# A change to a kernel

A Trainium2 kernel in raw Bass. Each change is traced through the code before it is run; then its result is given, and at the end why.

## The inputs

From the reference program:

~~~python
D_MODEL = 1024
BATCH = 1
SEQ = 256
DEPTH = 2
N_META = 16
EPS = 1e-6
GATE_CLAMP = 1.0 - 1e-6
CONV_DIM = D_MODEL // 2
CONV_K = 31
MLA_HEADS = D_MODEL // 128
Q_RANK = D_MODEL // 4
KV_RANK = D_MODEL // 8
NOPE_DIM = 64
ROPE_DIM = 32
V_DIM = 64
QK_DIM = NOPE_DIM + ROPE_DIM
ROPE_BASE = 10000.0
Q_BLOCK = 128
HGRN_HEADS = D_MODEL // 256
HGRN_DK = 128
HGRN_DV = (D_MODEL // 2) // HGRN_HEADS
HGRN_CHUNK = 64
D_FF = 4 * D_MODEL
N_BRANCH = 3
SPLIT_SIZES = (
    2 * CONV_DIM,
    Q_RANK,
    KV_RANK,
    ROPE_DIM,
    HGRN_HEADS * HGRN_DK,
    HGRN_HEADS * HGRN_DK,
    HGRN_HEADS * HGRN_DV,
    HGRN_HEADS * HGRN_DV,
    N_BRANCH * D_MODEL,
)
SPLIT_POINTS = tuple(int(s) for s in np.cumsum(SPLIT_SIZES)[:-1])
N_IN = int(sum(SPLIT_SIZES))
DEEPNORM_ALPHA = (2.0 * DEPTH) ** 0.25
DEEPNORM_BETA = (8.0 * DEPTH) ** -0.25
LN_EPS = 1e-5
N_ATTN_HEADS = 8
REL_BUCKETS = 32
REL_MAX_DIST = 2048
A_HEADS = 8
A_HEAD_DIM = D_MODEL // 16
A_BLOCK = 128
def setup_inputs(seed=0):
    out = dict(first_inputs(seed))
    for name, value in second_inputs(seed + 1).items():
        if name != "x":
            out[name + "_2"] = value
    return out
def setup_inputs(seed=0):
    import zlib
    import numpy as np
    out = dict(_drawn_inputs(seed))
    spreads = {}
    factors = {'conv_ln_b': 4.386,
     'q_a_norm_g': 3.512,
     'q_norm_g': 3.492,
     'k_norm_g': 3.84,
     'rel_bias_2': 4.632,
     'ab_conv_2': 2.825,
     'ab_head_norm_2': 34.105,
     'c_gate_b_2': 8.0,
     'c_cmp_pos_2': 4.663,
     'moe_br_g_2': 7.07,
     'moe_br_e_2': 26.068}
    for name, (base, spread) in spreads.items():
        noise = np.random.default_rng([zlib.crc32(name.encode()), seed]).standard_normal(out[name].shape)
        drawn = base * np.exp(spread * noise) if base else spread * noise
        out[name] = jnp.asarray(drawn.astype(out[name].dtype))
    for name, factor in factors.items():
        out[name] = (out[name] * factor).astype(out[name].dtype)
    return out
~~~

## The kernel

This version passes the check below. Parts that the changes do not touch are left out, as marked.

~~~python
from contextlib import ExitStack
import numpy as np
import concourse.bass as bass
from concourse import mybir
F32 = mybir.dt.float32
F32R = mybir.dt.float32r
I32 = mybir.dt.int32
ALU = mybir.AluOpType
ACT = mybir.ActivationFunctionType
AX = mybir.AxisListType
D = 1024
KT = D // 128
# ... lines 13 to 15 left out
T = SEQ + N_META
TOK1 = [(0, 128), (128, 128), (256, T - 256)]
TP = 288
# ... lines 19 to 21 left out
HEADS = 8
# ... lines 23 to 36 left out
NEG = -1e30
# ... lines 38 to 57 left out
def weight_stream(i):
    out = []
    for l in range(DEPTH):
        w = i["w_in"][l]
        at = np.cumsum([0, 1024, 256, 128, 32, 512, 512, 512, 512, 3072])
        conv, cq, ckv, rope, hq, hf, hi, hg, gate = (w[:, at[j] : at[j + 1]] for j in range(9))
# ... lines 64 to 104 left out
    at, out = 0, {}
# ... lines 106 to 122 left out
        at, n = PARAMS[name]
# ... lines 124 to 149 left out
        at = PARAMS[f"rbias{l}"][0]
# ... lines 151 to 164 left out
        at, n = CONSTS[name]
# ... lines 166 to 185 left out
    put("eps", np.tile([EPS, LN_EPS], (128, 1)))
    put("rank", np.tile([4.0, 3.0, 2.0, 1.0], (128, 1)))
    return out
class Lane:
    def __init__(self, eng, step):
        self.eng, self.step, self.count = eng, step, {}
    def __call__(self, ins, sem=None):
        sem = sem or self.step
# ... lines 194 to 200 left out
        self.slot, self.turn, self.before, self.last = [], [], [], {}
# ... lines 202 to 208 left out
        before = self.last.get(slot)
# ... lines 210 to 221 left out
        self.splits, self.split, self.next, self.paused = splits, split, 0, False
# ... lines 223 to 236 left out
    def take(self, pe, key, bank=None):
# ... lines 238 to 241 left out
        assert key not in self.of, key
# ... lines 243 to 256 left out
    def await_read(self, eng, key):
        b, n = self.of[key]
        eng.wait_ge(self.free[b], n + 1)
def build_program(nc, stream, params, consts, x_in, out, scratch):
    n_chunks = stream.shape[0] // 128
    with ExitStack() as ctx:
        def sb(name, *shape, dtype=F32, stack=ctx):
            return stack.enter_context(nc.sbuf_tensor(name, [128, *shape], dtype))
        sems = {}
        def sem(name):
            if name not in sems:
                sems[name] = ctx.enter_context(nc.semaphore(name))
            return sems[name]
# ... lines 270 to 276 left out
        RS = sb("RS", TP)
        MU = sb("MU", TP)
        psum = ctx.enter_context(nc.psum_tensor("psum", [128, 8, 512], F32))
        SM = sb("SM", 264)
# ... lines 281 to 284 left out
        with ExitStack() as phase:
            MIX = sb("MIX", KT, T, stack=phase)
            GATE1 = sb("GATE1", KT, T, stack=phase)
            HN = sb("HN", KT, T, stack=phase)
            GATES = [sb("GATE0", KT, T, stack=phase), GATE1]
# ... lines 290 to 292 left out
        with ExitStack() as parts:
# ... lines 294 to 306 left out
            with ExitStack() as phase:
# ... lines 308 to 310 left out
                XG_HI, XG_LO = (sb(f"XG_{p}", KT, 384, dtype=F32R, stack=phase) for p in ("HI", "LO"))
# ... lines 312 to 326 left out
        def at_region(*shape):
            n = int(np.prod(shape))
            v = region[:, used[0] : used[0] + n]
            used[0] += n
            assert used[0] <= region.shape[1], (used[0], region.shape)
            if len(shape) == 2:
                return v.rearrange("p (a b) -> p a b", a=shape[0])
            if len(shape) == 3:
                return v.rearrange("p (a b c) -> p a b c", a=shape[0], b=shape[1])
            return v
        HC = at_region(4, T + CONV_K - 1)
        CO = at_region(4, T)
        HB = at_region(4, TP)
        HK = at_region(4, TP)
        HQ = at_region(4, TP)
        HG = at_region(4, T)
        HV = at_region(3, 512)
        HR = RS[:, :T]
        CQ = at_region(2, T)
        CKV = at_region(T)
        MV = HV
        KR = at_region(T)
        work = used[0]
        HKK = at_region(4, TP)
        HD = [at_region(1024 + 4 * 256) for _ in range(2)] + [SQ[:, : 1024 + 4 * 256]]
        HA = [at_region(TP + 96) for _ in range(2)]
        HAT = at_region(3, 4, TP)
        used[0] = work
        QH = at_region(HEADS, T)
        KH = at_region(HEADS, T)
        RSQ = at_region(HEADS, T)
        P2 = [at_region(3, T) for _ in range(2)] + [SQ[:, : 3 * T].rearrange("p (i t) -> p i t", i=3)]
        PT2 = [at_region(432) for _ in range(2)]
# ... lines 360 to 362 left out
        AQ = at_region(KT, 256)
        AK = at_region(KT, 256)
        AV = at_region(2, 512)
        BV = at_region(2, 512)
        BIN = at_region(8, 259)
        BC = at_region(8, 256)
        SBO = at_region(4, 256)
        YAB = at_region(KT, 256)
        ROWS = SQ[:, :2048].rearrange("p (r t) -> p r t", r=8)
        COLS = at_region(16)
        P = [GATES[1][:, :, :].rearrange("p k t -> p (k t)")[:, 512 * j : 512 * j + 512].rearrange("p (i t) -> p i t", i=2) for j in range(4)]
        P += [MIX[:, :, :].rearrange("p k t -> p (k t)")[:, 512 * j : 512 * j + 512].rearrange("p (i t) -> p i t", i=2) for j in range(2)]
        PT = [at_region(384) for _ in range(4)]
        PC = [SM[:, 130 + 32 * j : 162 + 32 * j].rearrange("p (i t) -> p i t", i=2) for j in range(3)]
        PCT = [at_region(256) for _ in range(2)]
# ... lines 378 to 384 stand in the diff
            return PAR[:rows, at : at + n]
        def cst(name, lo=0, n=None, rows=128):
            at, w = CONSTS[name]
            return CST[:rows, at + lo : at + lo + (w if n is None else n)]
        def ones(k, m):
            return cst("ones", 0, m, k)
        ident = lambda k: cst("ident", 0, k, k)
        HT = XT[:, :, N_META:T]
        LOGITS = SQ[:20, 2048:2304]
        banks = Banks(psum, [sem(f"bank_full{b}") for b in range(8)], [sem(f"bank_free{b}") for b in range(8)])
# ... lines 395 to 403 left out
        def _(pe):
# ... lines 405 to 408 left out
            def mm(dst, w, x, start=True, stop=True, done=None):
                if isinstance(w, tuple):
                    mm(dst, w[0], x[0], start, False)
                    mm(dst, w[0], x[1], False, False)
                    mm(dst, w[1], x[0], False, stop, done)
                    return
                ins = nc.tensor.matmul(dst, w, x, start=start, stop=stop, skip_group_check=True)
                if done is not None:
                    ins.then_inc(done, 1)
                    filled(done)
                elif state["release"]:
                    ins.then_inc(state["release"].pop(0), 1)
# ... lines 421 to 480 left out
            def start():
                dst, done = take("bucket_bias")
                mm(dst[:HEADS, :384], PAR[:BUCKETS, PARAMS["rel"][0] : PARAMS["rel"][0] + HEADS], cst("bucket", rows=BUCKETS), done=done)
# ... lines 484 to 522 left out
            def branch_out(l, b, c):
                src, name = ((CO, "conv_done"), (HO, "hgrn_done"), (OT, None))[b]
                ready = till(name, 4 * l) if name else lambda k: banks.await_read(pe, ("pv", l, k))
# ... lines 526 to 545 left out
            def hgrn_values(l):
                banks.await_read(pe, ("turned", l, NB - 1))
                banks.await_read(pe, ("hi", l, 2))
# ... lines 549 to 680 left out
            def turn_probs(key, ready, count, p):
                pe.wait_ge(sem(ready), count)
                dst, done = take(*key)
                for i, s, b in ((0, 0, 0), (1, 0, 128), (1, 1, 256)):
                    turn(dst[:, b : b + 128], p[:, i, 128 * s : 128 * s + 128], 128, done if s else None)
# ... lines 686 to 753 left out
                pe.wait_ge(sem("before"), l + 1)
# ... lines 755 to 826 left out
            def wide_down(l, e, c):
# ... lines 828 to 832 left out
                hi, lo = hidden_parts[e]
                for m in range(KT):
                    mm(total(l, m // 2)[0][:, 256 * (m % 2) : 256 * (m % 2) + 256], columns(w, 128 * m, 128), (hi[:, c, :], lo[:, c, :]),
# ... lines 836 to 882 left out
            def c_in():
                for j in range(4):
                    project(("c_src", j), x_parts if j else ht, 256, ready=(till("ln_done", KT), till("x_split", 3 * KT))[j] if j < 2 else None)
                for j in range(8):
                    project(("c_q", j), x_parts, 256)
                for j in range(4):
                    project(("c_k", j), x_parts, 256)
# ... lines 890 to 895 left out
                        mm(dst[:, :24], ht_tok(k, 128 * i, 128), PAR[:, at + 24 * k : at + 24 * k + 24], False, k == 7, done if k == 7 else None)
            def compress(s):
                pe.wait_ge(sem("blocks"), s + 1)
                dst, done = take("c_hidden", s)
                for c in range(8):
# ... lines 901 to 907 stand in the diff
                    pe.wait_ge(sem("c_gelu"), s + 1)
                    dst, done = take("c_hidden_turned", s)
                    for j in range(2):
                        turn(dst[:, 32 * j : 32 * j + 30], CHID[:30, 2 * s, 128 * j : 128 * j + 128], 30, done if j else None)
                    banks.await_read(pe, ("c_hidden_turned", s))
                    hid = CHID[:, 2 * s + 1, :]
                    for g in range(1 + s):
                        dst, done = take("c_cmp", s, g)
                        for j in range(2):
                            wt = w[:, 256 * s + 128 * j : 256 * s + 128 * j + 128]
                            if s == 0:
                                mm(dst[:, :30], wt, hid[:, 32 * j : 32 * j + 30], j == 0, j == 1, done if j else None)
# ... lines 920 to 941 stand in the diff
            def c_values(h):
                g = h // 4
                dst, done = take("c_pv", h)
                for b in range(2):
                    banks.await_read(pe, ("c_turned", h, b))
# ... lines 947 to 949 left out
                banks.await_read(pe, ("c_turned", h, 2))
                mm(dst[:, 0:256], VC[:15, g, :], PCT[h % 2][:15, :], False, True, done)
            steps = locals()
            for name, *args in SCHEDULE:
                if name in steps:
                    steps[name](*args)
                splits.marks["step", name, *args] = (len(splits.chunks), state["n"])
            splits.known = frozenset(splits.chunks)
            assert state["n"] == n_chunks, (state["n"], n_chunks)
        def bc(ap, shape):
            return ap.to_broadcast(shape)
# ... lines 961 to 965 left out
        def _(act):
# ... lines 967 to 972 left out
            follow = Follower(splits, split)
            def fn(dst, src, f, sem_=None, **kw):
                lane(nc.scalar.activation(dst, src, f, **kw), sem_)
            def fn_free(dst, src, f, key, **kw):
                nc.scalar.activation(dst, src, f, **kw).then_inc(banks.freed(key), 1)
                banks.await_read(act, key)
                follow(key)
            def wait_bank(*key):
                return banks.await_(act, key)
            def evacuate(key, dst, n=T, f=ACT.Copy, rows=128, **kw):
                fn_free(dst, wait_bank(*key)[:rows, :n], f, key, **kw)
            def root(key, dst, n, count, rows=128, eps=0):
                evacuate(key, dst, n, ACT.Sqrt, rows, scale=1.0 / count, bias=cst("eps", eps, 1, rows))
            def ready_root():
                fn(RS[:1, T : T + 1], cst("eps", 0, 1, 1), ACT.Sqrt)
            def start():
                act.wait_ge(sem("lower_bound_args"), 1)
                fn(ST[:, 8:16], ST[:, 8:16], ACT.Exp, sem("lower_bound_exps"))
# ... lines 991 to 994 left out
            def store_bias():
                banks.await_read(act, ("bucket_bias",))
                act.dma_start(scratch, MIX[:HEADS, 0:2, :].rearrange("p a b -> p (a b)")[:, :384]).then_inc(sem("bias_stored"), 16)
                act.wait_ge(sem("bias_stored"), 16)
            def norm(r):
                if r == 0:
                    act.wait_ge(sem("x_loaded"), 16)
                for k in range(KT):
# ... lines 1003 to 1006 left out
                    fn(SQ[:, T * k : T * k + T], XT[:, k, :], ACT.Square, sem("norm_squares"))
# ... lines 1008 to 1010 left out
                root(("norm", r), RS[:, :T], T, D)
            def conv_in(l):
                for j in range(4):
                    evacuate(("conv_g", l, j), MIX[:, j, :], f=ACT.Sigmoid)
            def hgrn_in(l):
# ... lines 1016 to 1021 left out
                for i, (_, n) in enumerate(TOK1):
                    evacuate(("hi", l, i), HV[:n, i, :], 512, ACT.Silu, n)
            def mla_in(l):
                for j in range(2):
                    src = wait_bank("cq", l, j)
                    fn(SQ[:, T * (4 + j) : T * (5 + j)], src[:, :T], ACT.Square, sem("latent_squares") if j else None)
                    fn_free(CQ[:, j, :], src[:, :T], ACT.Copy, ("cq", l, j))
                src = wait_bank("ckv", l)
                fn(SQ[:, T * 6 : T * 7], src[:, :T], ACT.Square, sem("latent_squares"))
# ... lines 1031 to 1039 left out
            def hgrn_gates(l):
                at = first_column(l)
                fn(GATES[1][:, :, at:], GATES[1][:, :, at:], ACT.Sigmoid, sem("hgrn_gates"))
            def conv_norm(l):
                act.wait_ge(sem("conv_centered"), l + 1)
                fn(SQ[:, : 4 * T], CO[:, :, :].rearrange("p k t -> p (k t)"), ACT.Square, sem("conv_squares"))
                root(("conv_var", l), RS[:, :T], T, 512)
                act.wait_ge(sem("conv_scaled"), l + 1)
                for j in range(4):
                    fn(CO[:, j, :], CO[:, j, :], ACT.Silu, sem("conv_done"),
                       scale=par(f"clng{l}")[:, j : j + 1], bias=par(f"clnb{l}")[:, j : j + 1])
            def hgrn_prep(l):
                act.wait_ge(sem("clamped"), l + 1)
                fn(HB[:, :, :T], HB[:, :, :T], ACT.Ln, sem("logs"), scale=-1.0, bias=1.0)
                act.wait_ge(sem("strip_args"), l + 1)
                fn(HKK[:, :, :], HKK[:, :, :], ACT.Exp, sem("strip_exps"))
            def hgrn_args(l, i):
                act.wait_ge(sem("clamped_args"), NB * l + i + 1)
                n = 1024 + 4 * SB * i
                fn(HD[i % 3][:, :n], HD[i % 3][:, :n], ACT.Exp, sem("decay_exps"))
# ... lines 1060 to 1063 left out
            def hgrn_values(l):
                for h in range(4):
                    evacuate(("ho", l, h), HO[:, h, :T])
                fn(SQ[:, : 4 * T].rearrange("p (h t) -> p h t", h=4), HO[:, :, :T], ACT.Square, sem("hgrn_squares"))
# ... lines 1068 to 1081 left out
            def head_squares(l, which):
# ... lines 1083 to 1085 left out
                fn(SQ[:QK, : HEADS * T], src, ACT.Square, sem("head_squares"))
            def key_rows(l):
                fn(KH[NOPE:QK, :, :], bc(KR[NOPE:QK, None, :], [ROPE, HEADS, T]), ACT.Copy)
            def turned_key_rows(l):
                act.wait_ge(sem("key_turned"), l + 1)
                fn(KH[NOPE:QK, :, :], bc(MU[NOPE:QK, None, :T], [ROPE, HEADS, T]), ACT.Copy, sem("keys_turned"))
# ... lines 1092 to 1096 left out
            def att_scores(l, h):
                act.wait_ge(sem("att_max"), HEADS * l + h + 1)
                s = 16 * (h % 3)
                for i, (lo, n) in enumerate(TOK1):
                    p = P2[h % 3][:n, i, : lo + n]
                    fn(p, p, ACT.Exp, sem("att_exps"), scale=QUERY_SCALE[:n, i, h : h + 1], bias=SM[:n, s + 4 + i : s + 5 + i], accum_out=SM[:n, s + 8 + i : s + 9 + i])
            def att_turn(l, h):
                src = wait_bank("att_turned", l, h)
                if h >= 2:
                    wait_bank("pv", l, h // 2 - 1)
# ... lines 1107 to 1138 left out
            def bo_gates():
                fn(SBO[:, :, :], SBO[:, :, :], ACT.Sigmoid, sem("bo_gates"))
            def b_gates():
                act.wait_ge(sem("forget_abs"), 1)
                fn(ROWS[:4, 5, :], ROWS[:4, 5, :], ACT.Exp, scale=-1.0)
                fn(ROWS[:4, 5, :], ROWS[:4, 5, :], ACT.Ln, sem("forget_logs"), bias=1.0)
            def gate_rows():
                banks.await_read(act, ("gate_cols",))
                floors = COLS[:, :].rearrange("p (i c) -> p i c", i=2)[:, :, 4:8]
                fn(floors, floors, ACT.Exp, sem("floors"))
            def b_conv():
                act.wait_ge(sem("b_convolved"), 1)
                fn(BC[:, :, :], BC[:, :, :], ACT.Silu, sem("b_silu"))
            def a_scores(h):
                act.wait_ge(sem("a_max"), h + 1)
                s = 32 + 16 * (h % 2)
                for i in range(2):
                    p = P[h % 2][:, i, : 128 * i + 128]
                    fn(p, p, ACT.Exp, sem("a_exps"), bias=SM[:, s + 4 + i : s + 5 + i], accum_out=SM[:, s + 8 + i : s + 9 + i])
# ... lines 1158 to 1166 left out
            def b_scores(h):
                if h == 0:
                    follow.paused = True
                    act.wait_ge(sem("floors"), 1)
                for i in range(2):
                    act.wait_ge(sem("b_masked"), 2 * h + i + 1)
                    p = P[2 + h % 2][:, i, : 128 * i + 128]
                    fn(p, p, ACT.Exp, sem("b_exps"), bias=COLS[:, 8 * i + h : 8 * i + h + 1])
# ... lines 1175 to 1178 left out
            def b_mean(g):
                act.wait_ge(sem("b_centered"), g + 1)
                fn(SQ[:, 512 * g : 512 * g + 512], YAB[:, 4 + 2 * g : 6 + 2 * g, :].rearrange("p h t -> p (h t)"), ACT.Square, sem("b_squares"))
                if g == 0:
                    ready_root()
            def b_root(g):
                root(("b_var", g), AQ[:, 2 * g : 2 * g + 2, :].rearrange("p h t -> p (h t)"), 512, 128, eps=1)
            def layer_norm(r):
                ready_root()
                for k in range(KT):
                    act.wait_ge(sem("ln_centered"), KT * r + k + 1)
                    fn(SQ[:, 256 * k : 256 * k + 256], HT[:, k, :], ACT.Square, sem("ln_squares"))
                root(("ln_var", r), RS[:, :256], 256, D, eps=1)
# ... lines 1192 to 1194 left out
                for k in range(KT):
                    act.wait_ge(sem("ln_scaled"), KT * r + k + 1)
                    fn(HT[:, k, :], HT[:, k, :], ACT.Identity, sem("ln_done"),
# ... lines 1198 to 1200 left out
            def x_high(tiles):
                for k in tiles:
                    fn(X_HI[:, k, :], HT[:, k, :], ACT.Copy, sem("x_hi"))
            def x_tok_high(l, i):
                for h in range(2):
                    fn(XK_HI[:, i, 512 * h : 512 * h + 512], wait_bank("x_tok", l, i, h), ACT.Copy, sem("x_tok_hi"))
            def abreast(l, *step):
                follow.to(min(splits.marks["step", step[0], l, *step[1:]][0] + SPLIT - 1, splits.first["moe", l, "last"] + 1))
            def moe_lead(l):
                first = lambda part, e, c=0: splits.first["moe", l, part, e, c]
                ahead = SPLIT - 1
                follow.to(first("gate", 0) + 2)
                x_tok_high(l, 0)
                follow.to(first("gate", 0) + 3)
                x_tok_high(l, 1)
                follow.to(first("gate", 0) + 5)
                for i in range(2):
                    act.wait_ge(sem("group_max"), l + 1)
                    s = RT[:, 56 + 4 * i : 60 + 4 * i]
                    fn(s, RT[:, 20 * i : 20 * i + 4], ACT.Exp, sem("group_exps"), bias=RT[:, 42 + i : 43 + i], accum_out=RT[:, 44 + i : 45 + i])
                act.wait_ge(sem("top_gap"), l + 1)
                fn(RT[:, 46:48], RT[:, 46:48], ACT.Exp, sem("top_exps"))
                follow.to(first("up", 0) + ahead)
                for q in range(2):
                    evacuate(("moe", l, "gate", 0, q), SGM[:, 2 * q : 2 * q + 2, :], 512, ACT.Silu)
                for k in range(KT):
                    follow.to(first("up" if k < 4 else "gate", k // 4, k % 4) + 1 + ahead)
                    if k == 4:
                        evacuate(("slots", l, 0), DT[:, 0:2, :], 512)
                        src = wait_bank("slots", l, 1)
                        fn(DT[:, 2, :], src[:, :256], ACT.Copy)
# ... lines 1232 to 1251 left out
            def rows_turn(l, e):
                abreast(l, "rows_turn", e)
                fn(HS_HI[:, :, :], wait_bank("moe", l, "turned", e)[:, :].rearrange("p (c n) -> p c n", c=4), ACT.Copy, sem("rows_hi"))
            def rows_down(l, e, c):
                if (e % GROUP, c) == (GROUP - 1, 3):
                    abreast(l, "rows_down", e, c)
                    s = e // GROUP - 1
                    for h in range(2):
                        src = wait_bank("moe", l, "rows", s, h)[:, :].rearrange("p (c n) -> p c n", c=4)
                        fn(slot_rows(XG_HI, s)[:, 4 * h : 4 * h + 4, :], src, ACT.Copy, sem("rows_out_hi"))
            def moe_done(l):
                follow.to(splits.first["moe", l, "last"] + 1)
                follow.ceilings.pop(0)
            def c_in():
                for j in range(4):
                    evacuate(("c_src", j), BIN[:, j, :256], 256)
                for j in range(8):
                    evacuate(("c_q", j), AQ[:, j, :], 256, scale=C_SCALE)
                for j in range(4):
                    evacuate(("c_k", j), AK[:, j, :], 256)
                follow(("c_v", "chunks"))
                for i in range(2):
                    evacuate(("c_v", i), AV[:, i, :], 512)
# ... lines 1275 to 1282 stand in the diff
                    fn_free(CHID[:, 2 * s + 1, :64].rearrange("p (j n) -> p j n", j=2)[:, :, :30], src, ACT.Copy, ("c_hidden_turned", s))
                    for g in range(1 + s):
                        if s == 0:
                            evacuate(("c_cmp", s, g), KC[:, :], 30)
# ... lines 1287 to 1311 stand in the diff
        @block.vector
        def _(dve):
            lane = Lane(dve, sem("vector_step"))
            def split(s, n):
                dve.wait_ge(split_hi, s + 1)
                lane(nc.vector.tensor_tensor(W_LO[:, s % SPLIT, :], ring_slot(n), W_HI[:, s % SPLIT, :].bitcast(F32), ALU.subtract), split_lo)
            follow = Follower(splits, split)
            def tt(dst, a, b, op, done=None):
                lane(nc.vector.tensor_tensor(dst, a, b, op), done)
            def ts(dst, a, s1, s2, op0, op1=None, done=None):
                ins = nc.vector.tensor_scalar(dst, a, s1, s2, op0) if op1 is None else nc.vector.tensor_scalar(dst, a, s1, s2, op0, op1)
                lane(ins, done)
# ... lines 1324 to 1327 left out
            def wait_bank(*key):
                return banks.await_(dve, key)
            def free(ins, *key):
                ins.then_inc(banks.freed(key), 1)
                banks.await_read(dve, key)
                follow(key)
            def split_tile(hi, lo, x, done):
                lane(nc.vector.tensor_copy(hi, x))
                tt(lo, x, hi.bitcast(F32), ALU.subtract, done)
# ... lines 1337 to 1339 left out
            def reciprocal_root(key, ap):
                banks.await_read(dve, key)
                lane(nc.vector.reciprocal(ap, ap))
# ... lines 1343 to 1346 left out
            def start():
                zeros()
                lane(nc.vector.memset(SM[:, :], 0.0))
# ... lines 1350 to 1358 left out
                lane(nc.vector.reciprocal(ST[:, 16:20], ST[:, 16:20]))
# ... lines 1360 to 1364 left out
                ts(ST[:, 0:8], ST[:, 20:28], -1.0, 1.0, ALU.mult, ALU.add)
                src = wait_bank("bucket_bias")
                flat = MIX[:HEADS, 0:2, :].rearrange("p a b -> p (a b)")[:, :384]
# ... lines 1368 to 1371 left out
            def bias():
                for g in range(4):
                    src = wait_bank("bias", g)[:, :].rearrange("p (h c) -> p h c", h=2)
                    mask = bc(cst("causal", 128, 256)[:, None, :], [128, 2, 256])
                    count = bc(cst("logcount")[:, None, :], [128, 2, 256])
                    tt(BIAS_C[:, 2 * g : 2 * g + 2, :], src, mask, ALU.add)
                    free(nc.vector.tensor_tensor(BIAS_A[:, 2 * g : 2 * g + 2, :], src, count, ALU.add), "bias", g)
            def norm(r):
# ... lines 1380 to 1382 left out
                reciprocal_root(("norm", r), RS[:, :T])
                g = par(f"norm{1 + r % 2}{r // 2}")
                for k in range(KT):
                    stt(HN[:, k, :], XT[:, k, :], g[:, k : k + 1], RS[:, :T], ALU.mult, ALU.mult, sem("normed"))
# ... lines 1387 to 1392 left out
            def conv_in(l):
                for j in range(4):
                    src = wait_bank("conv_a", l, j)
                    banks.await_read(dve, ("conv_g", l, j))
                    free(nc.vector.tensor_tensor(HC[:, j, CONV_K - 1 :], src[:, :T], MIX[:, j, :], ALU.mult), "conv_a", l, j)
            def conv_taps(l):
                for j in range(3):
                    for i in range(CONV_K):
                        x, w, b = tap(l, j, i)
                        if i == 0:
                            ts(CO[:, j, :], x, w, b, ALU.mult, ALU.add)
                        else:
                            stt(CO[:, j, :], x, w, CO[:, j, :], ALU.mult, ALU.add, sem(f"conv_out{j}") if i == CONV_K - 1 else None)
            def conv_norm(l):
                mean(("conv_mean", l), MU[:, :T], T, 512)
                tt(CO[:, :, :], CO[:, :, :], bc(MU[:, None, :T], [128, 4, T]), ALU.subtract, sem("conv_centered"))
                reciprocal_root(("conv_var", l), RS[:, :T])
                tt(CO[:, :, :], CO[:, :, :], bc(RS[:, None, :T], [128, 4, T]), ALU.mult, sem("conv_scaled"))
            def branch_out(l, b, c):
                at = first_column(l)
                gate_, mix = GATES[b % 2][:, :, at:], MIX[:, :, at:]
# ... lines 1414 to 1424 left out
            def hgrn_prep(l):
# ... lines 1426 to 1428 left out
                ts(HB[:, :, :T], HK[:, :, :T], CLAMP, None, ALU.min, done=sem("clamped"))
# ... lines 1430 to 1439 left out
                tt(k4, bc(s4[:, :, 0:1], [128, 4 * TP // SS, SS]), s4, ALU.subtract, sem("strip_args"))
# ... lines 1441 to 1443 left out
            def hgrn_clamp(l, i):
                dve.wait_ge(sem("decay_args"), NB * l + i + 1)
                ts(HD[i % 3][:, :1024], HD[i % 3][:, :1024], 0.0, None, ALU.min, done=sem("clamped_args"))
# ... lines 1447 to 1464 left out
            def hgrn_norm(l):
                banks.await_read(dve, ("hgrn_var", l))
                lane(nc.vector.reciprocal(HR[:4, :], HR[:4, :]), sem("row_roots"))
# ... lines 1468 to 1472 left out
            def mla_norm(l):
                reciprocal_root(("cq_var", l), RS[:, :T])
                for k in range(2):
                    stt(CQ[:, k, :], CQ[:, k, :], par(f"qa{l}")[:, k : k + 1], RS[:, :T], ALU.mult, ALU.mult, sem("latents") if k else None)
# ... lines 1477 to 1483 left out
            def hgrn_values(l):
# ... lines 1485 to 1489 left out
                tt(MU[r, :T], MU[r, :T], RS[r, :T], ALU.add, sem("key_turned"))
# ... lines 1491 to 1500 left out
            def head_recips(l):
                banks.await_read(dve, ("head_var", l, 1))
                lane(nc.vector.reciprocal(MU[:HEADS, :T], MU[:HEADS, :T]), sem("row_roots"))
                lane(nc.vector.reciprocal(HR[:HEADS, :], HR[:HEADS, :]), sem("row_roots"))
# ... lines 1505 to 1521 left out
            def att_scores(l, h):
# ... lines 1523 to 1530 left out
                tt(SM[:, s + 4 : s + 7], SM[:, s : s + 3], QUERY_MINUS[:, :, h], ALU.mult, sem("att_max"))
            def att_norm(l, h):
# ... lines 1533 to 1536 left out
                for i, (lo, n) in enumerate(TOK1):
                    p = P2[h % 3][:n, i, : lo + n]
                    ts(p, p, SM[:n, s + 12 + i : s + 13 + i], None, ALU.mult, done=sem("att_probs") if i == 2 else None)
# ... lines 1540 to 1555 left out
            def b_gates():
# ... lines 1557 to 1566 left out
                ts(ROWS[:4, 1:3, :], ROWS[:4, 1:3, :], -1.0, None, ALU.mult, done=sem("gate_rows"))
# ... lines 1568 to 1581 left out
            def b_conv():
                dve.wait_ge(sem("b_silu"), 1)
                ts(BC[:, 0:4, :], BC[:, 0:4, :], C_SCALE, None, ALU.mult, done=sem("bqk_ready"))
# ... lines 1585 to 1588 left out
            def a_scores(h):
# ... lines 1590 to 1597 left out
                ts(SM[:, s + 4 : s + 6], SM[:, s : s + 2], -1.0, None, ALU.mult, done=sem("a_max"))
            def a_norm(h):
# ... lines 1600 to 1602 left out
                for i in range(2):
                    p = P[h % 2][:, i, : 128 * i + 128]
                    ts(p, p, SM[:, s + 12 + i : s + 13 + i], None, ALU.mult, done=sem("a_probs") if i else None)
            def b_scores(h):
                if h == 0:
                    follow.paused = True
                for i in range(2):
# ... lines 1610 to 1613 left out
                    tt(P[2 + h % 2][:, i, :n], src[:, :n], cst("causal", 256 - 128 * i, n), ALU.add, sem("b_masked"))
                    free(nc.vector.memset(SM[:, 31:32], 0.0), "b_row", h, i)
            def b_norm_weights(h):
# ... lines 1617 to 1626 left out
                for i in range(2):
                    p = P[2 + h % 2][:, i, : 128 * i + 128]
                    ts(p, p, SM[:, s + i : s + i + 1], None, ALU.mult, done=sem("b_weights") if i else None)
# ... lines 1630 to 1660 left out
            def layer_norm(r):
# ... lines 1662 to 1669 left out
                ts(BEF[:, :], cst("causal", 256, 128), 0.0, None, ALU.is_lt, done=sem("before"))
# ... lines 1671 to 1678 left out
            def ln_scale(r, tiles):
                for k in tiles:
                    if r % 2 == 0 and k < KT - 1:
                        dve.wait_ge(sem("router_read"), (KT - 1) * (r // 2) + k + 1)
                    tt(HT[:, k, :], HT[:, k, :], RS[:, :256], ALU.mult, sem("ln_scaled"))
# ... lines 1684 to 1690 left out
            def router(l):
# ... lines 1692 to 1696 left out
                ts(RT[:, 42:44], RT[:, 40:42], -1.0, None, ALU.mult, done=sem("group_max"))
# ... lines 1698 to 1740 left out
            def expert_weights(l):
                s4 = [128, 2, 4]
                for i in range(2):
                    e = RT[:, 80:96].rearrange("p (g j) -> p g j", g=4)
                    tt(e, RT[:, 20 * i + 4 : 20 * i + 20].rearrange("p (g j) -> p g j", g=4), bc(MS[:, 32 + 4 * i : 36 + 4 * i, None], [128, 4, 4]), ALU.mult)
# ... lines 1746 to 1750 left out
                stt(RT[:, 96:104], RT[:, 104:112], NEG, RT[:, 96:104], ALU.mult, ALU.add)
# ... lines 1752 to 1756 left out
                ts(RT[:, 50:52], RT[:, 46:48], 1.0, None, ALU.add)
                tt(RT[:, 50:52], RT[:, 50:52], RT[:, 44:46], ALU.mult)
                lane(nc.vector.reciprocal(RT[:, 50:52], RT[:, 50:52]))
                tt(RT[:, 52:54], RT[:, 50:52], RT[:, 46:48], ALU.mult)
                tt(one, one, bc(RT[:, 50:52, None], s4), ALU.mult)
                tt(two, two, bc(RT[:, 52:54, None], s4), ALU.mult)
                tt(one, one, two, ALU.add)
                for i in range(2):
                    ts(SM[:, 232 + 4 * i : 236 + 4 * i], RT[:, 104 + 4 * i : 108 + 4 * i], MS[:, 16 + i : 17 + i], None, ALU.mult, done=sem("expert_gates"))
            def wide_hidden(l, e, q):
                at = slice(2 * q, 2 * q + 2)
                hi, lo = hidden_parts[e]
# ... lines 1769 to 1771 left out
                tt(HE[:, at, :], HE[:, at, :], bc(GB[:, e : e + 1, :], [128, 2, 256]), ALU.mult)
                split_tile(hi[:, at, :], lo[:, at, :], HE[:, at, :], sem("hidden"))
# ... lines 1774 to 1785 left out
            def rows_down(l, e, c):
                if (e % GROUP, c) == (GROUP - 1, 3):
                    abreast(l, "rows_down", e, c)
                    s = e // GROUP - 1
                    for h in range(2):
                        dve.wait_ge(sem("rows_out_hi"), 6 * l + 2 * s + h + 1)
                        src = wait_bank("moe", l, "rows", s, h)[:, :].rearrange("p (c n) -> p c n", c=4)
                        hi, lo = (slot_rows(tile, s)[:, 4 * h : 4 * h + 4, :] for tile in (XG_HI, XG_LO))
                        free(nc.vector.tensor_tensor(lo, src, hi.bitcast(F32), ALU.subtract), "moe", l, "rows", s, h)
            def split_x(r, tiles=range(KT)):
# ... lines 1796 to 1801 left out
            def abreast(l, *step):
                follow.to(min(splits.marks["step", step[0], l, *step[1:]][0] + SPLIT - 1, splits.first["moe", l, "last"] + 1))
            def moe_lead(l):
# ... lines 1805 to 1807 left out
                follow.to(first("gate", 0) + 1)
                x_low(l, range(2, 4))
                follow.to(first("gate", 0) + 2)
                x_low(l, range(4, KT))
                follow.to(first("gate", 0) + 3)
                x_tok_low(l, 0)
                follow.to(first("gate", 0) + 4)
                x_tok_low(l, 1)
                follow.to(first("gate", 0) + 5)
                expert_weights(l)
                for k in range(KT):
                    if k == 4:
                        follow.to(first("gate", 1) + ahead)
                        banks.await_read(dve, ("gate_rows", l, 1))
                        wide_hidden(l, 0, 0)
                        follow.to(first("gate", 1) + 1 + ahead)
                        wide_hidden(l, 0, 1)
                    follow.to(first("up" if k < 4 else "gate", k // 4, k % 4) + 1 + ahead)
# ... lines 1826 to 1830 left out
            def moe_done(l):
                follow.to(splits.first["moe", l, "last"] + 1)
                for q in range(4):
                    src = wait_bank("moe", l, "total", q)[:, :].rearrange("p (k n) -> p k n", k=2)
                    x = HT[:, 2 * q : 2 * q + 2, :]
                    ins = nc.vector.scalar_tensor_tensor(x, x, ALPHA, src, ALU.mult, ALU.add)
                    free(ins, "moe", l, "total", q)
                follow.ceilings.pop(0)
# ... lines 1839 to 1852 stand in the diff
                        lane(nc.vector.memset(a, 0.0))
            def compress(s):
# ... lines 1855 to 1860 stand in the diff
                for i in range(2):
                    n = 128 * i + 128
                    for b in range(2):
                        src = wait_bank("c", h, i, b)
                        c = s + 2 * (b + 1) + i
# ... lines 1866 to 1871 stand in the diff
                    bias_ = BIAS_C[:, h, 128 * (1 - i) + 31 :: 16]
                    ins = nc.vector.tensor_tensor_reduce(PC[h % 3][:, i, :n], src[:, 16 * i : 16 * i + n], bias_, 1.0, NEG, ALU.add, ALU.max, SM[:, s + i : s + i + 1])
                    if i:
# ... lines 1875 to 1899 stand in the diff
        @block.gpsimd
        def _(pool):
            lane = Lane(pool, sem("gpsimd_step"))
            def start():
                for l in range(DEPTH):
# ... lines 1905 to 1918 left out
            def hgrn_args(l, i):
# ... lines 1920 to 1927 left out
                lane(nc.gpsimd.tensor_tensor(qq, bc(b[:, None, :, :], shape), bc(ref, shape), ALU.subtract), None if i else sem("decay_args"))
                if i:
                    kk = d[:, 1024 : 1024 + 4 * lo].rearrange("p (h s) -> p h s", h=4)
                    lane(nc.gpsimd.tensor_tensor(kk, bc(HB[:, :, lo : lo + 1], [128, 4, lo]), HB[:, :, :lo], ALU.subtract), sem("decay_args"))
# ... lines 1932 to 1940 left out
            for name, *args in SCHEDULE:
                if name in steps:
                    steps[name](*args)
# ... lines 1944 to 1996 left out
def schedule():
# ... lines 1998 to 2025 left out
    s += [("split_x", -1), ("ab_in",), ("a_scores", 0)]
# ... lines 2027 to 2032 left out
    for h in range(H4 - 1):
        s += [("b_norm_weights", h), ("b_scores", h + 1), ("bo_in", h + 1), ("b_turn", h)]
        s += [("bo_gates",)] if h == H4 - 2 else []
        s += [("b_values", h)]
    s += [("b_norm_weights", H4 - 1), ("b_mean", 0), ("b_turn", H4 - 1), ("y_chunks",), ("b_var", 0), ("b_root", 0), ("split_a",), ("b_recip", 0)]
# ... lines 2038 to 2047 stand in the diff
        s += [("layer_norm", 2 * l + 1)]
    return s
def kernel(**inputs):
    from concourse import bacc, mybir as _mybir
    from concourse.bass_utils import run_bass_kernel_spmd
# ... lines 2053 to 2068 left out
~~~

## The check

Each version is built for the chip and then run in the instruction-level simulator with its race detector on. The run must end, and the outputs must be finite and agree with the reference within bounds. A version can fail by a data race, a semaphore race, a deadlock, NaN or inf, wrong values, a read of memory that it has not written, or a refusal by the build. The simulator fills memory that was never written with NaN and refuses most reads of bytes that still belong to an earlier tile. The race detector takes semaphore waits and drains, with what follows from them, as order. Queue order serves between TensorE's matmuls and transposes, except in the row-tile case below; on another engine it does not order a compute instruction's write after an earlier compute instruction's read, whatever the distance. It also counts as data races, when nothing orders them, two engines on one PSUM bank and 32-partition quadrant, reads included; two matmuls from different row tiles of one tiling mode into one bank and quadrant; and two Pool instructions in which different Q7 cores both read or both write the same 16 partitions, the cores being counted from each operand's start partition. A wait on an engine's compute instruction covers its earlier compute instructions. Most reads of SBUF or PSUM bytes last written under another tensor's name are refused, padding included.

## Change 1, to the kernel above

~~~diff
--- before.py
+++ after.py
@@ -378,7 +378,7 @@
         KC = at_region(30)
         VC = at_region(2, 128)
         CG = at_region(2, 24)
-        BLK = at_region(960).rearrange("p (i n) -> p i n", i=32)
+        BLK = [b.rearrange("p (i n) -> p i n", i=32) for b in (at_region(960), MIX[:, :, :].rearrange("p k t -> p (k t)")[:, :960])]
         CHID = BC
         def par(name, rows=128):
             at, n = PARAMS[name]
@@ -901,7 +901,7 @@
                     w = chunk()
                     for j in range(4):
                         n = 4 * c + j
-                        mm(dst[:30, :256], BLK[:, n, :], w[:, 256 * j : 256 * j + 256], n == 0, n == 31, done if n == 31 else None)
+                        mm(dst[:30, :256], BLK[s][:, n, :], w[:, 256 * j : 256 * j + 256], n == 0, n == 31, done if n == 31 else None)
             def compress2():
                 w = chunk()
                 for s in range(2):
@@ -920,22 +920,34 @@
                             else:
                                 mm(dst[:15, :128], hid[:, 32 * j + 15 * g : 32 * j + 15 * g + 15], wt, j == 0, j == 1, done if j else None)
             def c_scores(h):
+                c_windows(h)
+                c_compressed(h)
+            def c_windows(h):
                 g = h // 4
                 if h == 0:
-                    for key in (("c_q", 7), ("c_k", 3), ("c_cmp", 0, 0), ("c_cmp", 1, 1)):
+                    for key in (("c_q", 7), ("c_k", 3)):
                         banks.await_read(pe, key)
                 for i in range(2):
                     q = AQ[:, h, 128 * i : 128 * i + 128]
                     for b in range(2):
                         dst, done = take("c", h, i, b)
                         mm(dst[:, : 128 * i + 128], q, AK[:, 2 * b + g, : 128 * i + 128], done=done)
+            def c_compressed(h):
+                g = h // 4
+                if h == 0:
+                    for key in (("c_cmp", 0, 0), ("c_cmp", 1, 1)):
+                        banks.await_read(pe, key)
                 dst, done = take("c_c", h)
                 for i in range(2):
                     mm(dst[:, 16 * i : 16 * i + 15], AQ[:, h, 128 * i : 128 * i + 128], KC[:, 15 * g : 15 * g + 15], done=done if i else None)
             def c_turn(h):
+                c_turn_windows(h)
+                c_turn_compressed(h)
+            def c_turn_windows(h):
                 for b in range(2):
-                    turn_probs(("c_turned", h, b), "c_probs", 3 * h + b + 1, P[2 * (h % 3) + b])
-                pe.wait_ge(sem("c_probs"), 3 * h + 3)
+                    turn_probs(("c_turned", h, b), "c_probs", (2 if h < 2 else 3) * h + b + 1, P[2 * (h % 3) + b])
+            def c_turn_compressed(h):
+                pe.wait_ge(sem("c_probs"), 5 + h if h < 2 else 3 * h + 3)
                 dst, done = take("c_turned", h, 2)
                 for i in range(2):
                     turn(dst[:15, 128 * i : 128 * i + 128], PC[h % 3][:, i, :15], 128, done if i else None)
@@ -1275,8 +1287,12 @@
                 for i in range(2):
                     evacuate(("c_gate", i), CG[:, i, :], 24, ACT.Sigmoid)
             def compress(s):
+                if s:
+                    fn(RS[:1, T : T + 1], cst("eps", 0, 1, 1), ACT.Gelu_apprx_tanh)
                 src = wait_bank("c_hidden", s)
                 fn(CHID[:30, 2 * s, :], src[:30, :256], ACT.Gelu_apprx_tanh, sem("c_gelu"))
+                if s:
+                    fn(RS[:1, T : T + 1], cst("eps", 0, 1, 1), ACT.Exp)
             def compress2():
                 for s in range(2):
                     src = wait_bank("c_hidden_turned", s)[:, :64].rearrange("p (j n) -> p j n", j=2)[:, :, :30]
@@ -1287,25 +1303,34 @@
                         else:
                             evacuate(("c_cmp", s, g), VC[:15, g, :], 128, rows=15)
             def c_scores(h):
-                act.wait_ge(sem("c_max"), h + 1)
+                c_exps(h, h + 4, range(3))
+            def c_windows(h):
+                if h < 2:
+                    c_exps(h, h + 1, (1, 2))
+            def c_compressed(h):
+                c_exps(h, h + 4, (0,) if h < 2 else (1, 2, 0))
+            def c_exps(h, maxima, branches):
+                act.wait_ge(sem("c_max"), maxima)
                 s = 64 + 20 * (h % 3)
-                for b in range(3):
+                for b in branches:
                     for i in range(2):
                         p = PC[h % 3][:, i, : 7 + 8 * i] if b == 0 else P[2 * (h % 3) + b - 1][:, i, : 128 * i + 128]
                         c = 2 * b + i
                         fn(p, p, ACT.Exp, sem("c_exps"), bias=SM[:, s + 6 + c : s + 7 + c], accum_out=SM[:, s + 12 + c : s + 13 + c])
             def c_turn(h):
+                c_turn_windows(h)
+                c_turn_compressed(h)
+            def c_turn_windows(h):
                 before = ("c_pv", h - 2) if h >= 2 else None
                 for b in range(2):
                     turned(("c_turned", h, b), PT[2 * (h % 2) + b], before)
+            def c_turn_compressed(h):
                 evacuate(("c_turned", h, 2), PCT[h % 2][:15, :], 256, rows=15)
             def c_values(h):
                 evacuate(("c_pv", h), YAB[:, h, :], 256)
             steps = locals()
             for name, *args in SCHEDULE:
-                follow.paused = name in ("blocks", "compress", "compress2")
-                if name == "c_scores" and args == [0]:
-                    follow(("step", "compress2"))
+                follow.paused = name in ("blocks", "compress", "compress2", "c_windows", "c_compressed", "c_norm_windows", "c_turn_windows")
                 if name in steps:
                     steps[name](*args)
                 follow(("step", name, *args))
@@ -1839,14 +1864,12 @@
             def blocks(s):
                 for g in range(2):
                     banks.await_read(dve, ("c_src", 2 * s + g))
-                if s:
-                    wait_bank("c_hidden", 0)
                 pos = par("pos")
                 for g in range(2):
                     x = BIN[:, 2 * s + g, :256].rearrange("p (c r) -> p r c", r=16)
                     for a in range(2):
                         pv = pos[:, 32 * s + 16 * a : 32 * s + 16 * a + 16, None]
-                        tt(BLK[:, 16 * a : 16 * a + 16, 15 * g : 15 * g + 15], x[:, :, a : a + 15], bc(pv, [128, 16, 15]), ALU.add,
+                        tt(BLK[s][:, 16 * a : 16 * a + 16, 15 * g : 15 * g + 15], x[:, :, a : a + 15], bc(pv, [128, 16, 15]), ALU.add,
                            sem("blocks") if (g, a) == (1, 1) else None)
                 if s == 0:
                     for a in PC:
@@ -1855,6 +1878,10 @@
                 dve.wait_ge(sem("c_gelu"), s + 1)
                 free(nc.vector.memset(SM[:, 31:32], 0.0), "c_hidden", s)
             def c_scores(h):
+                c_windows(h, False)
+                c_compressed(h, False)
+                c_negated(h, 0, 6)
+            def c_windows(h, alone=True):
                 s = 64 + 20 * (h % 3)
                 if h >= 3:
                     wait_bank("c_turned", h - 3, 2)
@@ -1866,6 +1893,10 @@
                         ins = nc.vector.tensor_tensor_reduce(P[2 * (h % 3) + b][:, i, :n], src[:, :n], BIAS_C[:, h, 256 - n :],
                                                              1.0, NEG, ALU.add, ALU.max, SM[:, c : c + 1])
                         free(ins, "c", h, i, b)
+                if alone:
+                    c_negated(h, 2, 4)
+            def c_compressed(h, alone=True):
+                s = 64 + 20 * (h % 3)
                 src = wait_bank("c_c", h)
                 for i in range(2):
                     n = 7 + 8 * i
@@ -1875,25 +1906,34 @@
                         free(ins, "c_c", h)
                     else:
                         lane(ins)
-                ts(SM[:, s + 6 : s + 12], SM[:, s : s + 6], NEG / 10, -1.0, ALU.max, ALU.mult, sem("c_max"))
+                if alone:
+                    c_negated(h, 0, 2)
+            def c_negated(h, at, n):
+                s = 64 + 20 * (h % 3) + at
+                ts(SM[:, s + 6 : s + 6 + n], SM[:, s : s + n], NEG / 10, -1.0, ALU.max, ALU.mult, sem("c_max"))
             def c_norm(h):
+                c_scale(h, 6 * h + 6, (1, 2, 0))
+            def c_norm_windows(h):
+                c_scale(h, 4 * h + 4, (1, 2))
+            def c_norm_compressed(h):
+                c_scale(h, 10 + 2 * h, (0,))
+            def c_scale(h, exps, branches):
                 s = 64 + 20 * (h % 3)
-                dve.wait_ge(sem("c_exps"), 6 * (h + 1))
+                lo, hi = 2 * min(branches), 2 * max(branches) + 2
+                dve.wait_ge(sem("c_exps"), exps)
                 banks.await_read(dve, ("c_gate", 1))
-                ts(SM[:, s + 12 : s + 18], SM[:, s + 12 : s + 18], 1e-30, None, ALU.max)
-                lane(nc.vector.reciprocal(SM[:, s : s + 6], SM[:, s + 12 : s + 18]))
-                f = SM[:, s : s + 6].rearrange("p (b i) -> p b i", b=3)
-                g = CG[:, :, :].rearrange("p i (b h) -> p b i h", b=3)[:, :, :, h]
+                ts(SM[:, s + 12 + lo : s + 12 + hi], SM[:, s + 12 + lo : s + 12 + hi], 1e-30, None, ALU.max)
+                lane(nc.vector.reciprocal(SM[:, s + lo : s + hi], SM[:, s + 12 + lo : s + 12 + hi]))
+                f = SM[:, s + lo : s + hi].rearrange("p (b i) -> p b i", i=2)
+                g = CG[:, :, :].rearrange("p i (b h) -> p b i h", b=3)[:, lo // 2 : hi // 2, :, h]
                 tt(f, f, g, ALU.mult)
-                for b in (1, 2, 0):
+                for b in branches:
                     for i in range(2):
                         p = PC[h % 3][:, i, : 7 + 8 * i] if b == 0 else P[2 * (h % 3) + b - 1][:, i, : 128 * i + 128]
                         ts(p, p, SM[:, s + 2 * b + i : s + 2 * b + i + 1], None, ALU.mult, done=sem("c_probs") if i else None)
             steps = locals()
             for name, *args in SCHEDULE:
-                follow.paused = name in ("blocks", "compress", "compress2")
-                if name == "c_scores" and args == [0]:
-                    follow(("step", "compress2"))
+                follow.paused = name in ("blocks", "compress", "compress2", "c_windows", "c_compressed", "c_norm_windows", "c_turn_windows")
                 if name in steps:
                     steps[name](*args)
                 follow(("step", name, *args))
@@ -2038,10 +2078,12 @@
     s += [("b_values", H4 - 1), ("b_mean", 1), ("b_scale", 0), ("b_var", 1), ("b_root", 1), ("b_recip", 1), ("b_scale", 1)]
     for l in range(2):
         if l:
-            s += [("split_x", 1), ("c_in",), ("blocks", 0), ("compress", 0), ("blocks", 1), ("compress", 1), ("compress2",), ("c_scores", 0), ("c_scores", 1)]
+            s += [("split_x", 1), ("c_in",), ("blocks", 0), ("blocks", 1), ("compress", 0), ("c_windows", 0), ("c_windows", 1)]
+            s += [("c_norm_windows", 0), ("c_norm_windows", 1), ("compress", 1), ("c_windows", 2), ("c_turn_windows", 0), ("c_turn_windows", 1), ("compress2",)]
+            s += [("c_compressed", h) for h in range(3)]
             for h in range(HEADS):
-                s += [("c_norm", h), ("c_turn", h)]
-                s += [("c_scores", h + 2)] if h + 2 < HEADS else []
+                s += [("c_norm_compressed", h), ("c_turn_compressed", h)] if h < 2 else [("c_norm", h), ("c_turn", h)]
+                s += [("c_scores", h + 2)] if 1 <= h < HEADS - 2 else []
                 s += [("c_values", h)] + ([("c_split", h - 2)] if h >= 2 else [])
             s += [("c_split", HEADS - 2), ("c_split", HEADS - 1)]
         s += [("y_out", l), ("layer_norm", 2 * l), ("router", l), ("order", l)] + experts_order(l)
~~~

### Trace

1. The diff, in order:
- `BLK` becomes two views: 960 floats of `region`, and `MIX[:, :960]`.
- PE `compress` reads `BLK[s]`.
- PE splits `c_scores` into windows (keys `c`) and compressed (`c_c`), splits the waits at h == 0, and splits `c_turn` with new `c_probs` counts.
- ACT `compress(1)` gains two activations on `RS[:1, T:T+1]`.
- ACT scores become `c_exps` with new `c_max` counts, and `c_turn` is split.
- ACT pauses in more steps; the catch-up at `c_scores 0` goes.
- DVE `blocks(1)` loses `wait_bank("c_hidden", 0)`.
- DVE scores split with `c_negated`, and the norm becomes `c_scale` with new `c_exps` counts.
- DVE gets the same pause change.
- The schedule interleaves heads 0 to 2 with the compression.

2. `BLK[1]` coverage. g in 0,1 and a in 0,1 write n = 0..31 and columns 0..29, so all 32*30 = 960 floats are written under the name MIX. PE reads them after `pe.wait_ge(sem("blocks"), s + 1)`. DVE increments once per `blocks`, so value 2 means `blocks(1)` is done. Both writers are DVE, so no other increment can meet the wait.

3. Is the removed wait needed? It kept `blocks(1)` from overwriting the single BLK while `compress(0)` read it. With separate buffers that hazard is gone. The same wait also implied that PE had left `c_in`. `blocks(1)` itself now waits only for `("c_src", 2)` and `("c_src", 3)`, so PE may still be in `c_in`. Does `x_parts` overlap MIX? Its placement is in the left-out lines. One printed indication: `bo_in` steps come after `b_scores`, which writes P[2], P[3] in GATE1; if `bo_in` projects the same `x_parts` (its body is not printed), those avoid that stretch. The x parts cannot then be two adjacent 8192-byte tiles from MIX's start, as the second would reach GATE1. This does not prove safety, but nothing printed shows an overlap. Older MoE reads by PE precede the `c_src` matmuls in its queue, and matmuls complete in program order, so the bank waits cover them.

4. P[4] and P[5] are MIX floats 0..1023, over `BLK[1]`. Who writes them first? `c_windows(2)`, on DVE, with 2*(2%3) = 4. It waits for bank `("c", 2, 0, 0)`, whose matmul PE issues after `compress(1)`. Matmuls start and complete in program order by the Trainium skill's TensorE page, so the reads of `BLK[1]` have ended. Heads 0 and 1 use P[0..3] in GATE1, away from `BLK[1]`.

5. `c_max` by hand. DVE: windows 0, 1, 2 give 1, 2, 3; compressed 0, 1, 2 give 4, 5, 6; scores 3..7 give 7..11. ACT waits h+1 = 1, 2 for windows 0, 1; h+4 = 4, 5, 6 for compressed; 7..11 for scores 3..7. All match. ACT skips windows 2 and does its three branches at compressed 2, after 6.

6. `c_exps`. ACT: windows 0 and 1 give 4 and 8; compressed 0 and 1 give 10 and 12; compressed 2 adds six, 18; head 3 gives 24, head 7 gives 48. DVE waits 4h+4 = 4, 8; 10+2h = 10, 12; 6h+6 = 18, 24, ..., 48. Equal throughout.

7. `c_probs`. DVE: norm windows 0 and 1 give 2 and 4; compressed 0 and 1 give 5 and 6; head 2 gives 7, 8, 9. PE waits 2h+b+1 = 1, 2, 3, 4; then 5+h = 5, 6; then 3h+b+1 = 7, 8 and 3h+3 = 9. For c_norm the branch order (1, 2, 0) agrees with PE's order.

8. SM columns. For head 0, s = 64: windows write 66..69, `c_negated(h, 2, 4)` writes 72..75, exps accumulate in 78..81, and `c_scale` puts reciprocals in 66..69. Compressed writes 64, 65, then 70, 71, then 76, 77. These are disjoint. With branches (1, 2), lo = 2 and hi = 6; f is [128, 2, 2] and g is the 1:3 slice, [128, 2, 2]. With (0,) both are [128, 1, 2]. With all three, 0..6 as before. The `ts` call passes op1 and done by position in the right places.

9. Head 3 reuses P[0..1], PC[0] and SM 64... DVE waits for `("c_turned", 0, 2)`, a bank PE fills after both window turns and the PC turn. The schedule places `c_turn_compressed 0` before `c_scores 3`, so this is satisfiable. Head 2 in PT slot 0 waits `("c_pv", 0)` through `before`, and `c_values 0` is earlier.

10. Moved first reads on PE. Windows need AQ and AK: `("c_q", 7)` and `("c_k", 3)` are waited. KC and VC are first read after `("c_cmp", 0, 0)` and `("c_cmp", 1, 1)` in `c_compressed(0)`; `c_values(0)` follows. PC memsets are in `blocks(0)`, before any compressed write by the same engine.

11. Banks: can the new order cycle? The allocator body is left out; cyclic use is tried. `c_hidden 0` and eight window banks make nine: the ninth needs `c_hidden 0` freed, done by DVE in `compress(0)` before its windows. Then `c_hidden 1`, four windows of head 2, four turned: nine again, freed by DVE `compress(1)`. DVE reaches it after `c_norm_windows(0)` and `(1)`, which need ACT's read of `("c_gate", 1)` and its exps 8, issued before ACT's `compress(1)`. `c_hidden_turned`, three `c_cmp` and three `c_c` use banks freed by DVE `c_windows(2)` and ACT's turned copies. No engine waits for something behind itself.

12. Followers: could ACT wait for a y_out chunk while PE needs ACT in compression? Every step from `blocks 0` to `c_compressed 2` is in the paused tuple on both engines, `c_norm_windows` and `c_turn_windows` included. The first unpaused step is `c_norm_compressed 0`. PE's path through `c_compressed(2)` then depends on nothing ACT or DVE has yet to issue, so chunks can load. The mark for that key exists, since PE records every SCHEDULE entry. DVE's low split waits for ACT's high split, and ACT has already received `c_max` 6. The removed catch-up is replaced by this one.

13. Chunk release: window matmuls all carry `done`, so none of them takes a release; that of the last chunk of `compress(0)` or `compress(1)` falls on a later matmul without `done`, after the next `chunk()`, in `compress(1)` or `compress2`. This delays a slot and cannot free it early. `compress(1)` needs its own first chunk loaded, and the last chunk of `compress(0)` would have been unreleased at that point before too, since `chunk()` came first there as well; the body of `chunk` is not printed.

14. New activations: they write `RS[:1, T:T+1]`, outside `RS[:, :T]`, from the written `eps` constant, just as `ready_root` does. SBUF operands on ScalarE are legal. In-place writes go through `lane`, and no printed line reads that element. Switching between gelu and exp is a table load placed by the compiler, not a value change.

15. CHID: gelu 0 writes row 0, gelu 1 row 2; turned results go to rows 1 and 3. BC has eight rows, and PE waits `c_gelu` s+1 before turning.

16. Weighing: every count matches, and both aliases in MIX are ordered. The riskiest access is DVE's early write of `MIX[:, :960]`. Its reader is closed by `sem("blocks")`, its next writer by the `("c", 2, 0, 0)` bank wait; the remaining doubt is an unprinted alias with `x_parts`. The forecast is a pass.

Verdict before the run: it passes the check (chance of passing: 77 in 100).

### Result

The version passed the check. It also gave the right result on a Trainium2 chip.

## Why change 1 passed

A near version failed with a data race:

~~~text
RaceCondition: Single-core race (core 0)
READ(SM) without proper synchronization with prior op WRITE(SM) which is Activation instruction #1010, but this READ is only synchronized with Activation instructions through #1009.
Prior Instruction I-17105 : ACT Activation wait:S[c_max]>=4 out=[dt.float32@SM_set+130:[[264, 128], [1, 7]], dt.float32@SM_set+76:[[264, 128], [1, 1]]] in=[dt.float32@SM_set+130:[[264, 128], [1, 7]], dt.float32@SM_set+70:[[264, 128], [1, 1]], 1, 0] func=ActivationFunctionType.Exp  update:S[c_exps]++1
[cut]
~~~

From that version to this one:

~~~diff
--- before.py
+++ after.py
@@ -1306,7 +1306,8 @@
                 c_exps(h, h + 4, range(3))
             def c_windows(h):
-                c_exps(h, h + 1, (1, 2))
+                if h < 2:
+                    c_exps(h, h + 1, (1, 2))
             def c_compressed(h):
-                c_exps(h, h + 4, (0,))
+                c_exps(h, h + 4, (0,) if h < 2 else (1, 2, 0))
             def c_exps(h, maxima, branches):
                 act.wait_ge(sem("c_max"), maxima)
~~~

The easiest place to break was the shared count `c_exps`. `c_norm_compressed` waits for `10 + 2 * h`, which assumes that only eight exponentials (heads 0 and 1, windows) come before head 0's compressed pair. `if h < 2:` in ACT's `c_windows` keeps that true: 4, 8, then 10 and 12 for the compressed pairs, then 18 once head 2 runs all six.

The near version ran head 2's window exponentials in `c_windows(2)`, before `c_compressed(0)`. They raised the count to 12, so DVE's wait for 10 no longer covered head 0's compressed pair, which then made counts 13 and 14. The message fits. Instruction #1010 waits `c_max` >= 4, works on seven columns at 130 (`PC[0]`) and accumulates into SM column 76, which is 64 + 12. The reader is not named; it is likely DVE's clamp in `c_scale(0, 10, (0,))`, which reads columns 76 and 77.

The rule comes from code and message: on a semaphore that one engine's compute instructions raise, a wait value must count every increment up to that of the instruction it is to cover, in the increments' issue order. The other risk, `BLK[1]` over `P[4]` and `P[5]`, is closed by the window bank wait of `c_windows(2)`.

The trace in hindsight. The forecast was right. Step 6 decided it: its counts 4, 8, 10, 12, 18, 24 and 48 recount correctly and match every DVE wait. Step 5 noted that ACT skips windows 2, which is the very difference from the near version, though step 16 ranked the MIX alias as the main risk instead. 

Step 3 rested on a guess about the unprinted placement of `x_parts`; step 11 on the left-out allocator; step 13 on the body of `chunk`. The pass settles those doubts for the simulated run, and the chip gave the right result as well, without proving each ordering there.

To carry over. When a change interleaves producer steps that share one counting semaphore, list the increments in the producer's new issue order and check that each consumer's wait value still covers the exact instruction whose output it reads.
